# Ordering of the Pool engine's two-step sums for the layer-norm mean and variance, and the shared `pair` and `usum` buffers

A Trainium2 kernel in raw Bass, reviewed for correctness before it was run.

## The reference

~~~python
import math
import jax, jax.numpy as jnp
from jax import lax
import numpy as np
D_MODEL = 2048
BATCH = 1
SEQ = 256
DEPTH = 2
N_MIXERS = 2
N_RET_LAYERS = (DEPTH + 1) // 2
N_POOL_LAYERS = DEPTH // 2
EPS = 1e-6
N_RET_HEADS = 8
RET_QK_DIM = D_MODEL
RET_V_DIM = 2 * D_MODEL
RET_HEAD_QK = RET_QK_DIM // N_RET_HEADS
RET_HEAD_V = RET_V_DIM // N_RET_HEADS
RET_GATE_DIM = RET_V_DIM
RET_IN_COLS = 2 * RET_QK_DIM + RET_V_DIM + RET_GATE_DIM
RET_CHUNK = 128
ROPE_BASE = 10000.0
POOL_WIDTH = 2 * D_MODEL
POOL_WINDOWS = (2, 4, 8, 16)
POOL_GROUPS = len(POOL_WINDOWS)
POOL_GROUP_DIM = POOL_WIDTH // POOL_GROUPS
def rms_norm(x, g):
    xf = x.astype(jnp.float32)
    y = xf * lax.rsqrt(jnp.mean(xf * xf, axis=-1, keepdims=True) + EPS)
    return (y * g.astype(jnp.float32)).astype(x.dtype)
def rope(x, seq_len):
    d = x.shape[-1]
    half = d // 2
    inv = ROPE_BASE ** (-jnp.arange(half, dtype=jnp.float32) / half)
    ang = jnp.arange(seq_len, dtype=jnp.float32)[:, None] * inv[None, :]
    cos = jnp.cos(ang)[None, :, None, :]
    sin = jnp.sin(ang)[None, :, None, :]
    x1, x2 = x[..., :half], x[..., half:]
    return jnp.concatenate([x1 * cos - x2 * sin, x1 * sin + x2 * cos], axis=-1)
def retention_log_decay():
    h = jnp.arange(N_RET_HEADS, dtype=jnp.float32)
    return jnp.log1p(-jnp.exp2(-5.0 - h))
def chunkwise_retention(q, k, v):
    B, S, H, dk = q.shape
    dv = v.shape[-1]
    C = RET_CHUNK
    NC = S // C
    lg = retention_log_decay()
    idx = jnp.arange(C, dtype=jnp.float32)
    diff = idx[:, None] - idx[None, :]
    mask = jnp.where(diff[None] >= 0,
                     jnp.exp(jnp.maximum(diff, 0.0)[None] * lg[:, None, None]), 0.0)
    q_decay = jnp.exp((idx[None, :] + 1.0) * lg[:, None])
    k_decay = jnp.exp((C - 1.0 - idx[None, :]) * lg[:, None])
    chunk_decay = jnp.exp(C * lg)
    def to_chunks(t):
        return t.reshape(B, NC, C, H, t.shape[-1]).transpose(1, 0, 3, 2, 4)
    qc, kc, vc = to_chunks(q), to_chunks(k), to_chunks(v)
    def body(state, inp):
        qi, ki, vi = inp
        scores = jnp.einsum('bhid,bhjd->bhij', qi, ki) * mask[None]
        inner = jnp.einsum('bhij,bhje->bhie', scores, vi)
        cross = jnp.einsum('bhid,bhde->bhie', qi * q_decay[None, :, :, None], state)
        new_state = (chunk_decay[None, :, None, None] * state
                     + jnp.einsum('bhjd,bhje->bhde', ki * k_decay[None, :, :, None], vi))
        return new_state, inner + cross
    state0 = jnp.zeros((B, H, dk, dv), jnp.float32)
    _, out = lax.scan(body, state0, (qc, kc, vc))
    return out.transpose(1, 0, 3, 2, 4).reshape(B, S, H, dv)
def retention_layer(x, g_norm, w_in, gn, w_out):
    B, S, _ = x.shape
    h = rms_norm(x, g_norm)
    p = h @ w_in
    q, k, v, z = jnp.split(p, [RET_QK_DIM, 2 * RET_QK_DIM, 2 * RET_QK_DIM + RET_V_DIM], axis=-1)
    q = rope(q.astype(jnp.float32).reshape(B, S, N_RET_HEADS, RET_HEAD_QK), S)
    k = rope(k.astype(jnp.float32).reshape(B, S, N_RET_HEADS, RET_HEAD_QK), S) * (RET_HEAD_QK ** -0.5)
    v = v.astype(jnp.float32).reshape(B, S, N_RET_HEADS, RET_HEAD_V)
    o = chunkwise_retention(q, k, v)
    mu = jnp.mean(o, axis=-1, keepdims=True)
    var = jnp.mean(jnp.square(o - mu), axis=-1, keepdims=True)
    o = ((o - mu) * lax.rsqrt(var + EPS)).reshape(B, S, RET_V_DIM) * gn.astype(jnp.float32)
    o = o.astype(x.dtype) * jax.nn.silu(z)
    return o @ w_out
def pooling_layer(x, g_norm, w_in, w_grp, b_grp, scale, w_out):
    B, S, _ = x.shape
    h = rms_norm(x, g_norm)
    p = h @ w_in
    u, z = jnp.split(p, [POOL_WIDTH], axis=-1)
    u = u.reshape(B, S, POOL_GROUPS, POOL_GROUP_DIM)
    uf = u.astype(jnp.float32)
    cs = jnp.concatenate([jnp.zeros((B, 1, POOL_GROUPS, POOL_GROUP_DIM), jnp.float32),
                          jnp.cumsum(uf, axis=1)], axis=1)
    t = jnp.arange(S)
    pooled = []
    for gi, w in enumerate(POOL_WINDOWS):
        lo = jnp.maximum(t + 1 - w, 0)
        cnt = jnp.minimum(t + 1, w).astype(jnp.float32)[None, :, None]
        win_sum = cs[:, 1:, gi] - jnp.take(cs[:, :, gi], lo, axis=1)
        pooled.append(win_sum / cnt)
    pooled = jnp.stack(pooled, axis=2)
    mix = (pooled - uf).astype(x.dtype)
    mix = jnp.einsum('bsgc,gcd->bsgd', mix, w_grp) + b_grp
    mix = mix.reshape(B, S, POOL_WIDTH) * scale
    return (mix * jax.nn.silu(z)) @ w_out
def first_inputs(seed: int = 0) -> dict:
    key = jax.random.key(seed)
    ks = jax.random.split(key, 13)
    f32 = jnp.float32
    nr, npl = N_RET_LAYERS, N_POOL_LAYERS
    return {
        "x": jax.random.normal(ks[0], (BATCH, SEQ, D_MODEL), f32),
        "ret_norm": 1.0 + 0.05 * jax.random.normal(ks[1], (nr, D_MODEL), f32),
        "ret_w_in": jax.random.normal(ks[2], (nr, D_MODEL, RET_IN_COLS), f32) * D_MODEL ** -0.5,
        "ret_gn": 1.0 + 0.05 * jax.random.normal(ks[3], (nr, RET_V_DIM), f32),
        "ret_w_out": jax.random.normal(ks[4], (nr, RET_V_DIM, D_MODEL), f32) * RET_V_DIM ** -0.5,
        "pool_norm": 1.0 + 0.05 * jax.random.normal(ks[5], (npl, D_MODEL), f32),
        "pool_w_in": jax.random.normal(ks[6], (npl, D_MODEL, 2 * POOL_WIDTH), f32) * D_MODEL ** -0.5,
        "pool_w_grp": jax.random.normal(ks[7], (npl, POOL_GROUPS, POOL_GROUP_DIM, POOL_GROUP_DIM), f32) * POOL_GROUP_DIM ** -0.5,
        "pool_b_grp": 0.01 * jax.random.normal(ks[8], (npl, POOL_GROUPS, POOL_GROUP_DIM), f32),
        "pool_scale": 1.0 + 0.1 * jax.random.normal(ks[9], (npl, POOL_WIDTH), f32),
        "pool_w_out": jax.random.normal(ks[10], (npl, POOL_WIDTH, D_MODEL), f32) * POOL_WIDTH ** -0.5,
        "final_norm": 1.0 + 0.05 * jax.random.normal(ks[11], (D_MODEL,), f32),
    }
def first_block(x, ret_norm, ret_w_in, ret_gn, ret_w_out, pool_norm, pool_w_in,
              pool_w_grp, pool_b_grp, pool_scale, pool_w_out, final_norm):
    h = x
    for i in range(DEPTH):
        j = i // N_MIXERS
        if i % N_MIXERS == 0:
            h = h + retention_layer(h, ret_norm[j], ret_w_in[j], ret_gn[j], ret_w_out[j])
        else:
            h = h + pooling_layer(h, pool_norm[j], pool_w_in[j], pool_w_grp[j],
                                  pool_b_grp[j], pool_scale[j], pool_w_out[j])
    return rms_norm(h, final_norm)
DEPTH_2 = 1
CHUNK = 64
PLE_DIM = 256
DN_HEADS = 16
DN_HEAD_DIM = 128
DN_WIDTH = DN_HEADS * DN_HEAD_DIM
SHORT_CONV = 4
CONV_CH = D_MODEL
CONV_KERNEL = 31
N_BRANCHES = 2
IN_SIZES = (3 * DN_WIDTH,
            DN_WIDTH,
            DN_HEADS,
            DN_HEADS,
            2 * CONV_CH,
            CONV_CH,
            N_BRANCHES * D_MODEL)
IN_COLS = sum(IN_SIZES)
def _split_points():
    return np.cumsum(np.array(IN_SIZES))[:-1].tolist()
def rmsnorm(x, g):
    xf = x.astype(jnp.float32)
    y = xf * lax.rsqrt(jnp.mean(xf * xf, axis=-1, keepdims=True) + EPS)
    return (y * g.astype(jnp.float32)).astype(x.dtype)
def layernorm(x, g, b):
    xf = x.astype(jnp.float32)
    mu = jnp.mean(xf, axis=-1, keepdims=True)
    var = jnp.mean(jnp.square(xf - mu), axis=-1, keepdims=True)
    y = (xf - mu) * lax.rsqrt(var + EPS)
    return (y * g.astype(jnp.float32) + b.astype(jnp.float32)).astype(x.dtype)
def l2norm(x):
    return x * lax.rsqrt(jnp.sum(x * x, axis=-1, keepdims=True) + EPS)
def causal_depthwise_conv(x, w):
    K = w.shape[0]
    xp = jnp.pad(x, ((0, 0), (K - 1, 0), (0, 0)))
    return lax.conv_general_dilated(
        xp, w[:, None, :].astype(x.dtype), window_strides=(1,), padding='VALID',
        dimension_numbers=('NWC', 'WIO', 'NWC'), feature_group_count=x.shape[-1])
def gated_delta_chunked(q, k, v, g, beta):
    B, S, H, Dk = q.shape
    nc = S // CHUNK
    def to_chunks(t):
        t = t.reshape((B, nc, CHUNK, H) + t.shape[3:])
        return jnp.moveaxis(t, 3, 1)
    q, k, v = to_chunks(q) * (Dk ** -0.5), to_chunks(k), to_chunks(v)
    g, beta = to_chunks(g), to_chunks(beta)
    gc = jnp.cumsum(g, axis=-1)
    idx = jnp.arange(CHUNK)
    causal = idx[:, None] >= idx[None, :]
    strict = idx[:, None] > idx[None, :]
    decay = jnp.exp(jnp.where(causal, gc[..., :, None] - gc[..., None, :], -jnp.inf))
    kb = k * beta[..., None]
    A = jnp.einsum('bhnid,bhnjd->bhnij', kb, k) * decay * strict
    eye = jnp.eye(CHUNK, dtype=jnp.float32)
    T = lax.linalg.triangular_solve(eye + A, jnp.broadcast_to(eye, A.shape),
                                    left_side=True, lower=True, unit_diagonal=True)
    u = jnp.einsum('bhnij,bhnjd->bhnid', T, v * beta[..., None])
    w = jnp.einsum('bhnij,bhnjd->bhnid', T, kb * jnp.exp(gc)[..., None])
    qk = jnp.einsum('bhnid,bhnjd->bhnij', q, k) * decay
    q_dec = q * jnp.exp(gc)[..., None]
    g_last = gc[..., -1]
    k_end = k * jnp.exp(g_last[..., None] - gc)[..., None]
    xs = tuple(jnp.moveaxis(t, 2, 0) for t in (u, w, qk, q_dec, k_end, g_last))
    def step(Sst, inp):
        u_n, w_n, qk_n, qd_n, ke_n, gl_n = inp
        v_new = u_n - jnp.einsum('bhid,bhde->bhie', w_n, Sst)
        o = jnp.einsum('bhid,bhde->bhie', qd_n, Sst) + jnp.einsum('bhij,bhje->bhie', qk_n, v_new)
        Sst = Sst * jnp.exp(gl_n)[..., None, None] + jnp.einsum('bhid,bhie->bhde', ke_n, v_new)
        return Sst, o
    S0 = jnp.zeros((B, H, Dk, v.shape[-1]), jnp.float32)
    _, o = lax.scan(step, S0, xs)
    return jnp.transpose(o, (1, 0, 3, 2, 4)).reshape(B, S, H, v.shape[-1])
def second_inputs(seed: int = 0) -> dict:
    key = jax.random.key(seed)
    ks = jax.random.split(key, 24)
    f32 = jnp.float32
    nrm = lambda k, shape, s: jax.random.normal(k, shape, f32) * s
    gain = lambda k, shape: 1.0 + 0.05 * jax.random.normal(k, shape, f32)
    dt = jnp.exp(jax.random.uniform(ks[7], (DEPTH_2, DN_HEADS), f32, np.log(1e-3), np.log(1e-1)))
    return {
        "x": nrm(ks[0], (BATCH, SEQ, D_MODEL), 1.0),
        "p": nrm(ks[1], (DEPTH_2, BATCH, SEQ, PLE_DIM), 1.0),
        "g_pre": gain(ks[2], (DEPTH_2, D_MODEL)),
        "w_in": nrm(ks[3], (DEPTH_2, D_MODEL, IN_COLS), D_MODEL ** -0.5),
        "b_gate": nrm(ks[4], (DEPTH_2, N_BRANCHES * D_MODEL), 0.02),
        "w_conv_qkv": nrm(ks[5], (DEPTH_2, SHORT_CONV, 3 * DN_WIDTH), SHORT_CONV ** -0.5),
        "a_log": jnp.log(jax.random.uniform(ks[6], (DEPTH_2, DN_HEADS), f32, 1.0, 16.0)),
        "dt_bias": dt + jnp.log(-jnp.expm1(-dt)),
        "g_dn_out": gain(ks[8], (DEPTH_2, DN_HEAD_DIM)),
        "w_dw": nrm(ks[9], (DEPTH_2, CONV_KERNEL, CONV_CH), CONV_KERNEL ** -0.5),
        "b_dw": nrm(ks[10], (DEPTH_2, CONV_CH), 0.02),
        "ln_g": gain(ks[11], (DEPTH_2, CONV_CH)),
        "ln_b": nrm(ks[12], (DEPTH_2, CONV_CH), 0.02),
        "w_br_a": nrm(ks[13], (DEPTH_2, DN_WIDTH, D_MODEL), DN_WIDTH ** -0.5),
        "w_br_b": nrm(ks[14], (DEPTH_2, CONV_CH, D_MODEL), CONV_CH ** -0.5),
        "w_out": nrm(ks[15], (DEPTH_2, D_MODEL, D_MODEL), D_MODEL ** -0.5),
        "g_post": gain(ks[16], (DEPTH_2, D_MODEL)),
        "w_ple_gate": nrm(ks[17], (DEPTH_2, D_MODEL, D_MODEL), D_MODEL ** -0.5),
        "w_ple_proj": nrm(ks[18], (DEPTH_2, PLE_DIM, D_MODEL), PLE_DIM ** -0.5),
        "g_ple": gain(ks[19], (DEPTH_2, D_MODEL)),
    }
def second_block(x, p, g_pre, w_in, b_gate, w_conv_qkv, a_log, dt_bias, g_dn_out, w_dw, b_dw,
              ln_g, ln_b, w_br_a, w_br_b, w_out, g_post, w_ple_gate, w_ple_proj, g_ple):
    B, S, _ = x.shape
    f32 = jnp.float32
    for i in range(DEPTH_2):
        h = rmsnorm(x, g_pre[i])
        proj = h @ w_in[i]
        qkv, z_a, b_raw, a_raw, glu_in, z_b, gate_logits = jnp.split(proj, _split_points(), axis=-1)
        qkv = jax.nn.silu(causal_depthwise_conv(qkv, w_conv_qkv[i]))
        q, k, v = jnp.split(qkv, 3, axis=-1)
        heads = lambda t: t.reshape(B, S, DN_HEADS, DN_HEAD_DIM).astype(f32)
        q, k, v = l2norm(heads(q)), l2norm(heads(k)), heads(v)
        beta = jax.nn.sigmoid(b_raw.astype(f32))
        g_log = -jnp.exp(a_log[i].astype(f32)) * jax.nn.softplus(a_raw.astype(f32) + dt_bias[i].astype(f32))
        o_a = gated_delta_chunked(q, k, v, g_log, beta)
        o_a = rmsnorm(o_a, g_dn_out[i]).reshape(B, S, DN_WIDTH).astype(x.dtype) * jax.nn.silu(z_a)
        y_a = o_a @ w_br_a[i]
        u = jax.nn.glu(glu_in, axis=-1)
        u = causal_depthwise_conv(u, w_dw[i]) + b_dw[i]
        u = jax.nn.silu(layernorm(u, ln_g[i], ln_b[i])) * jax.nn.silu(z_b)
        y_b = u @ w_br_b[i]
        gate_a, gate_b = jnp.split(jax.nn.sigmoid(gate_logits + b_gate[i]), N_BRANCHES, axis=-1)
        mixed = (gate_a * y_a + gate_b * y_b) @ w_out[i]
        x = x + rmsnorm(mixed, g_post[i])
        e = p[i] @ w_ple_proj[i]
        x = x + rmsnorm(jax.nn.sigmoid(x @ w_ple_gate[i]) * e, g_ple[i])
    return x
def setup_inputs(seed=0):
    out = dict(first_inputs(seed))
    for name, value in second_inputs(seed + 1).items():
        if name != "x":
            out[name + "_2"] = value
    return out
def reference(
    x, ret_norm, ret_w_in, ret_gn, ret_w_out, pool_norm, pool_w_in, pool_w_grp, pool_b_grp,
    pool_scale, pool_w_out, final_norm, p_2, g_pre_2, w_in_2, b_gate_2, w_conv_qkv_2, a_log_2,
    dt_bias_2, g_dn_out_2, w_dw_2, b_dw_2, ln_g_2, ln_b_2, w_br_a_2, w_br_b_2, w_out_2,
    g_post_2, w_ple_gate_2, w_ple_proj_2, g_ple_2,
):
    x = first_block(
        x, ret_norm, ret_w_in, ret_gn, ret_w_out, pool_norm, pool_w_in, pool_w_grp, pool_b_grp,
        pool_scale, pool_w_out, final_norm,
    )
    return second_block(
        x, p_2, g_pre_2, w_in_2, b_gate_2, w_conv_qkv_2, a_log_2, dt_bias_2, g_dn_out_2, w_dw_2,
        b_dw_2, ln_g_2, ln_b_2, w_br_a_2, w_br_b_2, w_out_2, g_post_2, w_ple_gate_2,
        w_ple_proj_2, g_ple_2,
    )
_drawn_inputs = setup_inputs
def setup_inputs(seed=0):
    import zlib
    import numpy as np
    out = dict(_drawn_inputs(seed))
    spreads = {}
    factors = {'pool_b_grp': 8.0, 'b_gate_2': 8.0, 'b_dw_2': 3.751, 'ln_g_2': 2.978, 'ln_b_2': 8.0}
    for name, (base, spread) in spreads.items():
        noise = np.random.default_rng([zlib.crc32(name.encode()), seed]).standard_normal(out[name].shape)
        drawn = base * np.exp(spread * noise) if base else spread * noise
        out[name] = __import__('jax').numpy.asarray(drawn.astype(out[name].dtype))
    for name, factor in factors.items():
        out[name] = (out[name] * factor).astype(out[name].dtype)
    return out
~~~

## The kernel before

This version failed with a data race:

~~~text
RaceCondition: Single-core race (core 0)
WRITE(pair) without proper synchronization with prior op READ(pair) which is Pool instruction #330, but this WRITE is only synchronized with Pool instructions through #329.
Prior Instruction I-1249 :  PL TensorTensor wait:S[sum_sb]>=1 out=[dt.float32@usum_set:[[512, 128], [1, 512]]] in=[dt.float32@usum_set:[[512, 128], [1, 512]], dt.float32@pair_set:[[512, 128], [1, 512]]] op=AluOpType.add  update:S[sum_sb]++1
Current Instruction I-1256 :  PL TensorTensor wait:S[long_tap3]>=93 out=[dt.float32@pair_set:[[512, 128], [1, 512]]] in=[dt.float32@uT_set+2048:[[4096, 128], [1, 512]], dt.float32@uT_set+2560:[[4096, 128], [1, 512]]] op=AluOpType.add  update:S[pair_sb]++1
~~~

Parts that the change does not touch are left out, as marked.

~~~python
from contextlib import ExitStack
import concourse.bass as bass
import numpy as np
from concourse import mybir
F32 = mybir.dt.float32
F32R = mybir.dt.float32r
ALU = mybir.AluOpType
ACT = mybir.ActivationFunctionType
AX = mybir.AxisListType
P = 128
SEQ = 256
NT = SEQ // P
DM = 2048
EPS = 1e-6
NB = 512
QT = NB // P
KPC = 2
RING = 4
K16 = DM // (KPC * P)
K32 = 2 * K16
RET_HEADS = 8
RET_QK = DM // RET_HEADS
HALF = RET_QK // 2
RET_V = 2 * DM
POOL_WINDOWS = (2, 4, 8, 16)
GROUPS = len(POOL_WINDOWS)
GDIM = 2 * DM // GROUPS
DN_HEADS = 16
HG = 4
TAPS = 4
LONG = 31
BLK = 32
ROWS = BLK // 4
LV = 34
TRI, REC = 5, 5
M1, TU, M2, UP, FIN = range(1, TRI + 1)
VN0, ST, R1, VN1, O1 = range(1, REC + 1)
R_PER, R_N = 3 * K16, RET_HEADS
RO_PER, RO_N = 2 * K32, 2
P_PER, P_N = 4 * K16 + 2 * (GDIM // (KPC * P)), GROUPS
D_PER, D_N = 4 * K16, 4
G_PER, G_N = 5 * K16, 4
Y_PER, Y_N = 2 * K16, 4
O_PER, O_N = 2 * K16, 2
E_PER = 4
R_AT = 0
RO_AT = R_AT + R_PER * R_N
P_AT = RO_AT + RO_PER * RO_N
PO_AT = P_AT + P_PER * P_N
D_AT = PO_AT + RO_PER * RO_N
G_AT = D_AT + D_PER * D_N
Y_AT = G_AT + G_PER * G_N
O_AT = Y_AT + Y_PER * Y_N
E_AT = O_AT + O_PER * O_N
PG_AT = E_AT + E_PER
CHUNKS = PG_AT + O_PER * O_N
LN_AT = 14
LN_VAR = LN_AT + 6
C_RN = 0
C_GN = C_RN + 16
C_PN = C_GN + 32
C_PS = C_PN + 16
C_PRE = C_PS + 32
C_DN = C_PRE + 16
C_LNG = C_DN + 1
C_LNB = C_LNG + 16
C_BDW = C_LNB + 16
C_WIN = C_BDW + 16
C_END = C_WIN + GROUPS * NT
T_N1, T_R, T_N2, T_P, T_N3, T_D, T_Y, T_X3 = 0, 4, 12, 16, 24, 28, 32, 36
M_N1, M_N2, M_FN, M_N3, M_POST, M_PLE = range(6)
def build(nc, dram):
    with ExitStack() as outer:
        sem_of = {}
        def sem(name):
            if name not in sem_of:
                sem_of[name] = outer.enter_context(nc.semaphore(name))
            return sem_of[name]
        def sb(stack, name, shape, dt=F32):
            return stack.enter_context(nc.sbuf_tensor(name, shape, dt))
# ... lines 81 to 83 left out
        H = sb(outer, "H", [P, NT, DM])
# ... lines 85 to 97 left out
        PS = outer.enter_context(nc.psum_tensor("PS", [P, 8, NB], F32))
        with ExitStack() as s:
            XS = sb(s, "XS", [P, NT, DM])
# ... lines 101 to 213 left out
        cum_rows = nc.dram_tensor("cum_rows", [NT, DN_HEADS, P], F32).ap()
        diag_in = nc.dram_tensor("diag_in", [P // BLK, NT * HG, BLK, BLK], F32).ap()
        diag_out = nc.dram_tensor("diag_out", [P // BLK, NT * HG, BLK, BLK], F32).ap()
# ... lines 217 to 241 left out
            sem(n) for n in "dn_in conv0_sb conv_tap kqv_sb dt_sub dt_sb sq_sb sqn_sb rk_sb".split())
        scratch_out, dt_in, xn_in, u_in = (sem(n) for n in "scratch_out dt_in xn_in u_in".split())
        inv_t, inv_done, esq_sb = (sem(n) for n in "inv_t inv_done esq_sb".split())
        k_ps, kn_sb, kb_sb, kt_ps, kt_sb, a_ps, a_sb, t0_sb, tri_ps, m1_sb, tu_sb, iu_sb, fin_sb = (
            sem(n) for n in ("k_ps kn_sb kb_sb kt_ps kt_sb a_ps a_sb t0_sb tri_ps m1_sb tu_sb iu_sb "
                             "fin_sb").split())
        q_ps, qk_ps, qk_sb, v_ps, vb_sb, ke_sb, rec_ps, rec_sb, vb1_sb, o1_sb = (
            sem(n) for n in "q_ps qk_ps qk_sb v_ps vb_sb ke_sb rec_ps rec_sb vb1_sb o1_sb".split())
        o1s_sb, osq_sb, omean_sb, ors_sb, zd_sb, od_sb = (
            sem(n) for n in "o1s_sb osq_sb omean_sb ors_sb zd_sb od_sb".split())
        g_in, bg_in, sgb_sb, g_read, wl_set, zb_sb, gate_add, ga_sb, fn_t2 = (
            sem(n) for n in "g_in bg_in sgb_sb g_read wl_set zb_sb gate_add ga_sb fn_t2".split())
        long_tap = [sem(f"long_tap{c}") for c in range(QT)]
        mean_ps, mean_sb, uc_sb, usq_sb, usq_ps, pair_sb, sum_sb, std_sb, un_sb, us_sb, ub_sb, ub_hi, ub_lo = (
            sem(n) for n in ("mean_ps mean_sb uc_sb usq_sb usq_ps pair_sb sum_sb std_sb un_sb us_sb ub_sb ub_hi "
                             "ub_lo").split())
        gb_sb, yt_sb, ym_sb, mo_sb, tail_in, mp_sb, eb_sb, sp_sb, es_sb, ep_sb, out_sb = (
            sem(n) for n in ("gb_sb yt_sb ym_sb mo_sb tail_in mp_sb eb_sb sp_sb es_sb "
                             "ep_sb out_sb").split())
        def half(bank, c):
            return PS[:, bank + c // 2, (c % 2) * SEQ:(c % 2 + 1) * SEQ]
        def heads(bank):
            return PS[:, bank:bank + 2].rearrange("p t (h n) -> p t h n", h=HG)
        def even_blocks(v):
            return v.rearrange("p t (b two m) -> p (t b) two m", two=2, m=BLK)[:, :, 0]
        def flat(v):
            return v[:].rearrange("p t h n -> p t (h n)")
        def scalar_of(v, i, t, h):
            return v[:, t, bass.ds(i * HG + h, 1)]
        def done(eng, q, j):
            eng.wait_ge(multiplied, q * RING + (RING + j + 1))
        @block.sync
        def _(sp):
            sp.dma_start(con[:], dram["con"]).then_inc(con_in, 16)
            x = dram["x"].rearrange("(t p) n -> p t n", p=P)
            def chunk(q, s):
                sp.wait_ge(lo_done, q * RING + (s + 1))
                sp.dma_start(raw[:, s].rearrange("p k n -> p (k n)"), dram["stream"][q * RING + s]).then_inc(raw_in[s], 16)
            for u in range(4):
                sp.dma_start(H[:, :, u * NB:(u + 1) * NB], x[:, :, u * NB:(u + 1) * NB]).then_inc(x_in[u], 16)
                if u == 0:
                    sp.dma_start(cols[:], dram["cols"]).then_inc(con_in, 16)
                chunk(0, u)
            with sp.Fori(1, (D_AT + 2 * RING) // RING) as i:
                for s in range(RING):
                    chunk(i, s)
            def decays_in(i):
                for t in range(NT):
                    rows = cum_rows[t:t + 1, bass.ds(i * HG, HG)].rearrange("a h n -> a (h n)")
                    sp.dma_start(dT[:, t].rearrange("p h n -> p (h n)"),
                                 rows.to_broadcast([P, NB])).then_inc(dt_in, 16)
            def delta_dma(i, first):
                q = i * (D_PER // RING) + (D_AT // RING + 2)
                for j in range(D_PER):
                    chunk(q + j // RING, j % RING)
                    if not first and j == 2:
                        sp.wait_ge(qk_sb, i)
                        decays_in(i)
                    if first and j == 11:
                        sp.wait_ge(cum_sb, 3)
                        sp.dma_start(cum_rows.rearrange("t h n -> (t h) n"), cumT[:]).then_inc(scratch_out, 16)
                        sp.wait_ge(scratch_out, 16)
                        decays_in(i)
                    if j == 14:
                        sp.wait_ge(kb_sb, i + 1)
                        sp.dma_start(xi[:], dram["eye"]).then_inc(xn_in, 16)
                    if j == 17:
                        sp.wait_ge(a_sb, i + 1)
                        for b in range(P // BLK):
                            cut = slice(b * BLK, (b + 1) * BLK)
                            sp.dma_start(diag_in[b].rearrange("m r c -> r m c"),
                                         aT[cut].rearrange("p t h n -> p (t h) n")[:, :, cut]).then_inc(scratch_out, 16)
                    if j == 18:
                        sp.wait_ge(scratch_out, i * 128 + 80)
                        for r in range(P // BLK):
                            sp.dma_start(xn[r * BLK:(r + 1) * BLK],
                                         diag_in.rearrange("b m r c -> (b m) (r c)")).then_inc(xn_in, 16)
                    if j == LV - 4:
                        sp.wait_ge(inv_done, i + 1)
                        for r in range(P // BLK):
                            rows = diag_out.rearrange("b m (o r) c -> r (b m) o c", r=P // BLK)[r]
                            sp.dma_start(rows, xi[r * BLK:(r + 1) * BLK]).then_inc(scratch_out, 16)
                    if j == LV - 3:
                        sp.wait_ge(scratch_out, i * 128 + 144)
                        for b in range(P // BLK):
                            cut = slice(b * BLK, (b + 1) * BLK)
                            sp.dma_start(iU[cut].rearrange("p t h n -> p (t h) n")[:, :, cut],
                                         diag_out[b].rearrange("m r c -> r m c")).then_inc(u_in, 16)
            delta_dma(0, True)
            with sp.Fori(1, D_N) as i:
                delta_dma(i, False)
            with sp.Fori(G_AT // RING + 2, CHUNKS // RING) as i:
                for s in range(RING):
                    chunk(i, s)
            out = dram["out"].rearrange("(t p) n -> p t n", p=P)
            for u in range(4):
                sp.wait_ge(out_sb, NT * (u + 1))
                sp.dma_start(out[:, :, u * NB:(u + 1) * NB], eb[:, :, u * NB:(u + 1) * NB]).then_inc(stored, 16)
            sp.wait_ge(stored, 4 * 16)
        @block.gpsimd
        def _(pool):
            nc.gpsimd.memset(mhalf[:], -0.5).then_inc(const_set, 1)
            nc.gpsimd.memset(epsilon[:], EPS).then_inc(const_set, 1)
            pool.wait_ge(const_set, 2)
            pool.wait_ge(hi_done, RING)
            pool.dma_start(rot[:], dram["rot"]).then_inc(rot_in, 16)
            pool.dma_start(dmask[:], dram["dmask"]).then_inc(rot_in, 16)
            def row_scale(use):
                pool.wait_ge(row_sum, use + 1)
                nc.gpsimd.tensor_scalar(ms[:, use], ssq[:, use], 1.0 / DM, EPS, ALU.mult, ALU.add).then_inc(row_ms, 1)
                pool.wait_ge(row_ms, use + 1)
                nc.gpsimd.tensor_tensor(rstd[:, use], ms[:, use], mhalf[:, 0:NT], ALU.pow).then_inc(row_rstd, 1)
            row_scale(M_N1)
            with pool.Fori(0, R_N) as i:
                pool.wait_ge(bst_done, i * (2 * NT) + 2 * NT)
                nc.gpsimd.tensor_tensor(rvar[:], mv[:, :, 1], epsilon[:, 0:NT], ALU.add).then_inc(rrs_done, 1)
                pool.wait_ge(rrs_done, i * 2 + 1)
                nc.gpsimd.tensor_tensor(rrs[:], rvar[:], mhalf[:, 0:NT], ALU.pow).then_inc(rrs_done, 1)
            pool.wait_ge(row_sq[M_N2], 8)
            pool.dma_start(pM[:], dram["pm"][0]).then_inc(pm_in, 16)
            row_scale(M_N2)
            def bias(i):
                pool.wait_ge(mix_hi, i * 4 + 4)
                pool.dma_start(pB[:], dram["pool_b"][i].to_broadcast([P, GDIM])).then_inc(pb_in, 16)
            bias(0)
            with pool.Fori(1, P_N) as i:
                pool.wait_ge(pb_used, i)
                pool.dma_start(pM[:], dram["pm"][i]).then_inc(pm_in, 16)
                bias(i)
            pool.wait_ge(t_ps, (T_P + 8) * 2)
            pool.dma_start(row[:], dram["final_norm"].to_broadcast([P, DM])).then_inc(row_in, 16)
            row_scale(M_FN)
            pool.wait_ge(row_sum, M_N3 + 1)
            pool.wait_ge(row_rstd, M_FN + 1)
            nc.gpsimd.tensor_tensor(ms[:, M_N3], ssq[:, M_N3], rstd[:, M_FN], ALU.mult).then_inc(fn_t, 1)
            pool.wait_ge(fn_t, 1)
            nc.gpsimd.tensor_tensor(ms[:, M_N3], ms[:, M_N3], rstd[:, M_FN], ALU.mult).then_inc(fn_t, 1)
            pool.wait_ge(fn_t, 2)
            nc.gpsimd.tensor_scalar(ms[:, M_N3], ms[:, M_N3], 1.0 / DM, EPS, ALU.mult, ALU.add).then_inc(row_ms, 1)
            pool.wait_ge(row_ms, M_N3 + 1)
            nc.gpsimd.tensor_tensor(rstd[:, M_N3], ms[:, M_N3], mhalf[:, 0:NT], ALU.pow).then_inc(row_rstd, 1)
            pool.wait_ge(row_rstd, M_N3 + 1)
            nc.gpsimd.tensor_tensor(both[:], rstd[:, M_N3], rstd[:, M_FN], ALU.mult).then_inc(both_done, 1)
            pool.dma_start(wbr[:], dram["w_ba"]).then_inc(ba_in, 16)
            pool.dma_start(dtb[:], dram["dt_bias"].to_broadcast([P, DN_HEADS])).then_inc(ba_in, 16)
            pool.dma_start(alog[:], dram["a_log"].to_broadcast([P, DN_HEADS])).then_inc(ba_in, 16)
            pool.dma_start(wcv[:], dram["w_conv"]).then_inc(dn_in, 16)
            pool.dma_start(fold[:], dram["fold"]).then_inc(ba_in, 16)
            def eight(v):
                return v.rearrange("p t h -> p (t h)")
            def inverse(i):
                x = xn.rearrange("p (r c) -> p r c", c=BLK)
                pool.wait_ge(xn_in, i * 80 + 80)
                for n in range(BLK - 1):
                    rows, width = n // 4 + 1, BLK - 1 - n
                    at = i * (2 * BLK - 2) + 2 * n
                    if n:
                        pool.wait_ge(inv_t, at)
                    term = xt[:, 0:rows * width].rearrange("p (r c) -> p r c", c=width)
                    nc.gpsimd.tensor_tensor(term, xi[:, 0:rows, n:n + 1].to_broadcast([P, rows, width]),
                                            x[:, n:n + 1, n + 1:].to_broadcast([P, rows, width]),
                                            ALU.mult).then_inc(inv_t, 1)
                    pool.wait_ge(inv_t, at + 1)
                    ins = nc.gpsimd.tensor_tensor(xi[:, 0:rows, n + 1:], xi[:, 0:rows, n + 1:], term, ALU.add)
                    ins.then_inc(inv_t, 1)
                pool.wait_ge(inv_t, (i + 1) * (2 * BLK - 2))
                pool.sem_inc(inv_done, 1)
            def out_scale(i):
                pool.wait_ge(omean_sb, i * 2 + 2)
                nc.gpsimd.tensor_tensor(eight(oms[:, 2]), eight(oms[:, 1]), mhalf[:, 0:8], ALU.pow).then_inc(ors_sb, 1)
            for i in range(D_N):
                if i:
                    out_scale(i - 1)
                else:
                    pool.wait_ge(beta_sb, 1)
                pool.wait_ge(sqn_sb, i * 2 + 1)
                nc.gpsimd.tensor_scalar(eight(rk[:, 0]), eight(sqn[:, 0]), EPS, None, ALU.add).then_inc(rk_sb, 1)
                pool.wait_ge(rk_sb, i * 3 + 1)
                nc.gpsimd.tensor_tensor(eight(rk[:, 1]), eight(rk[:, 0]), mhalf[:, 0:8], ALU.pow).then_inc(rk_sb, 1)
                pool.wait_ge(rk_sb, i * 3 + 2)
                nc.gpsimd.tensor_tensor(rkb[:], rk[:, 1], beta[:, :, i * HG:(i + 1) * HG], ALU.mult).then_inc(rk_sb, 1)
                pool.wait_ge(kt_ps, i + 1)
                pool.wait_ge(ke_sb, i + 1)
                nc.gpsimd.memset(iU[:], 0.0)
                inverse(i)
                pool.wait_ge(sqn_sb, i * 2 + 2)
                nc.gpsimd.tensor_scalar(eight(esq[:]), eight(sqn[:, 1]), EPS, P * EPS, ALU.add,
                                        ALU.mult).then_inc(esq_sb, 1)
            pool.wait_ge(tri_ps, D_N * TRI)
            pool.dma_start(wdw[:], dram["w_long"]).then_inc(g_in, 16)
            nc.gpsimd.memset(up[:, :, 0:LONG - 1], 0.0).then_inc(const_set, 1)
            pool.dma_start(bg[:], dram["b_gate"][0].to_broadcast([P, NB])).then_inc(bg_in, 16)
            out_scale(D_N - 1)
            def gate_bias(n):
                pool.wait_ge(gate_add, n)
                pool.dma_start(bg[:], dram["b_gate"][n].to_broadcast([P, NB])).then_inc(bg_in, 16)
            def add_tiles(n, tiles, to, first):
                if first:
                    nc.gpsimd.tensor_tensor(to, tiles[:, 0:2], tiles[:, 2:4], ALU.add).then_inc(sum_sb, 1)
                    return
                nc.gpsimd.tensor_tensor(pair[:], tiles[:, 0:2], tiles[:, 2:4], ALU.add).then_inc(pair_sb, 1)
                pool.wait_ge(pair_sb, n)
                pool.wait_ge(sum_sb, n)
                nc.gpsimd.tensor_tensor(to, to, pair[:], ALU.add).then_inc(sum_sb, 1)
            def group_sum(u):
                for c in range(QT):
                    pool.wait_ge(long_tap[c], (u + 1) * LONG)
                add_tiles(u, uT[:, 4 * u:4 * u + 4], usum[:], u == 0)
            def square_sum(u):
                pool.wait_ge(usq_sb, u + 1)
                if u == 0:
                    pool.wait_ge(mean_ps, 1)
                squared = ln_tmp[u % 2].rearrange("p (c n) -> p c n", c=4)
                if u == 0:
                    nc.gpsimd.tensor_tensor(usum[:], squared[:, 0:2], squared[:, 2:4], ALU.add).then_inc(sum_sb, 1)
                    return
                nc.gpsimd.tensor_tensor(pair[:], squared[:, 0:2], squared[:, 2:4], ALU.add).then_inc(pair_sb, 1)
                pool.wait_ge(pair_sb, G_N - 1 + u)
                pool.wait_ge(sum_sb, G_N + u)
                nc.gpsimd.tensor_tensor(usum[:], usum[:], pair[:], ALU.add).then_inc(sum_sb, 1)
            for u in range(G_N):
                gate_bias(u + 1)
                group_sum(u)
            gate_bias(G_N + 1)
            square_sum(0)
            gate_bias(G_N + 2)
            for u in range(1, 4):
                square_sum(u)
            gate_bias(G_N + 3)
            pool.wait_ge(t_ps, (T_Y + Y_N) * 2)
            pool.dma_start(pT[:], dram["pT"]).then_inc(tail_in, 16)
            pool.dma_start(rpost[:], dram["g_post"].to_broadcast([P, DM])).then_inc(tail_in, 16)
            pool.dma_start(rple[:], dram["g_ple"].to_broadcast([P, DM])).then_inc(tail_in, 16)
            row_scale(M_POST)
            row_scale(M_PLE)
        @block.scalar
        def _(act):
            def split_hi(q, j):
                s = j % RING
                act.wait_ge(raw_in[s], q * 16 + 16 * (j // RING + 1))
                act.wait_ge(multiplied, q * RING + (j + 1))
                nc.scalar.copy(whi[:, s], raw[:, s]).then_inc(hi_done, 1)
            def t_split_hi(use, dst, kt, scale, bank=6):
                for c in range(QT):
                    act.wait_ge(t_ps, use * 2 + (c // 2 + 1))
                    to = dst[:, bass.ds(kt + c, 1), :].rearrange("p a n -> p (a n)")
                    if scale is None:
                        nc.scalar.copy(to, half(bank, c)).then_inc(t_hi, 1)
                    else:
                        nc.scalar.activation(to, half(bank, c), ACT.Copy,
                                             scale=cols[:, bass.ds(scale(c), 1)]).then_inc(t_hi, 1)
            def squares(use, b, src, to):
                for t in range(NT):
                    if b:
                        act.wait_ge(row_sq[use], NT * (b - 1) + t + 1)
                    nc.scalar.activation(to[:, t], src[:, t], ACT.Square,
                                         accum_out=part[:, use, t, b:b + 1]).then_inc(row_sq[use], 1)
            def quarter(v, b):
                return v[:, :, b * NB:(b + 1) * NB]
            def by_token(to, bank, func, use, sem_to):
                for t in range(NT):
                    ins = nc.scalar.activation(to[:, t], PS[:, bank + t], func, scale=rstd[:, use, t:t + 1])
                ins.then_inc(sem_to, 1)
            nc.scalar.preload_act_table(ACT.Silu)
            act.wait_ge(con_in, 32)
            def norm1(u):
                t_split_hi(T_N1 + u, aH, 4 * u, lambda c: C_RN + 4 * u + c, 6 - 2 * (u % 2))
            norm1(0)
            split_hi(0, 0)
            norm1(1)
            for j in range(1, RING):
                split_hi(0, j)
            def head_tail(i):
                t_split_hi(i + T_R, oH, i * QT, lambda c: i * QT + (C_GN + c))
            def head(i, first):
                q = i * (R_PER // RING) + R_AT // RING
                for j in range(R_PER):
                    split_hi(q, j + RING)
                    if first and j in (1, 3):
                        norm1((j + 3) // 2)
                    if first and j == 4:
                        for b in range(4):
                            squares(M_N1, b, quarter(H, b), XS[:, :, b * NB:(b + 1) * NB])
                    if not first and j == 1:
                        head_tail(i - 1)
                    if j == 11:
                        act.wait_ge(qkT_ps, i + 1)
                        nc.scalar.copy(qkT[:].rearrange("p a h n -> p (a h n)"),
                                       PS[:, 6:8].rearrange("p b n -> p (b n)")).then_inc(qkT_sb, 1)
                    if j == 15:
                        done(act, q, j)
                        act.wait_ge(row_rstd, M_N1 + 1)
                        by_token(vH, 2, ACT.Copy, M_N1, v_sb)
                    if j == 16:
                        act.wait_ge(sT_sb, i * 3 + 1)
                        nc.scalar.copy(sTH[:], sT).then_inc(v_sb, 1)
                done(act, q, R_PER - 1)
                by_token(zR, 4, ACT.Silu, M_N1, z_sb)
            head(0, True)
            with act.Fori(1, R_N) as i:
                head(i, False)
            for b in range(4):
                q = (RO_AT + b * K32) // RING
                for j in range(K32):
                    split_hi(q, j + RING)
                    if b == 0 and j == 1:
                        head_tail(R_N - 1)
                    if b and j == 2:
                        t_split_hi(T_N2 + b - 1, aH, 4 * (b - 1), lambda c: C_PN + 4 * (b - 1) + c)
                act.wait_ge(h_out, 2 + b + 1)
                squares(M_N2, b, quarter(H, b), junk[:, 0])
            def group(i, first):
                q = i * (P_PER // RING) + P_AT // RING
                for j in range(P_PER):
                    split_hi(q, j + RING)
                    if j == 1:
                        if first:
                            t_split_hi(T_N2 + 3, aH, 12, lambda c: C_PN + 12 + c)
                        else:
                            group_tail(i - 1, 1)
                    if j in (7, 15):
                        done(act, q, j)
                        b = j // 8
                        act.wait_ge(row_rstd, M_N2 + 1)
                        by_token(pUH[:, :, b * NB:(b + 1) * NB], 2 * b, ACT.Copy, M_N2, pu_sb)
                    if j == 16:
                        act.wait_ge(pm_in, i * 16 + 16)
                        nc.scalar.copy(pMH[:], pM[:]).then_inc(pu_sb, 1)
                    if j == 19:
                        for b in range(4):
                            act.wait_ge(mix_ps, i * 4 + (b + 1))
                            nc.scalar.copy(mH[:, 2 * b:2 * b + 2].rearrange("p a n -> p (a n)"),
                                           PS[:, 4 + b]).then_inc(mix_hi, 1)
                    if j in (23, 31):
                        done(act, q, j)
                        b = j // 8 - 2
                        by_token(pZ[:, :, b * NB:(b + 1) * NB], 2 * b, ACT.Silu, M_N2, pz_sb)
                    if j == 38:
                        group_tail(i, 0)
            def group_tail(i, w):
                t_split_hi(i * 2 + (T_P + w), oH, i * 8 + 4 * w, lambda c: i * 8 + (C_PS + 4 * w + c))
            group(0, True)
            with act.Fori(1, P_N) as i:
                group(i, False)
            for b in range(4):
                q = (PO_AT + b * K32) // RING
                for j in range(K32 - 1):
                    split_hi(q, j + RING)
                    if b == 0 and j == 1:
                        group_tail(P_N - 1, 1)
                if b < 3:
                    split_hi(q, K32 - 1 + RING)
                act.wait_ge(h_out, 2 + 4 + b + 1)
                squares(M_FN, b, quarter(H, b), junk[:, 0])
                act.wait_ge(fn_t2, b + 1)
                squares(M_N3, b, quarter(H if b < 3 else XS, b), junk[:, 1])
            split_hi(q, K32 - 1 + RING)
            def norm3(u):
                t_split_hi(T_N3 + u, aH, 4 * u, lambda c: C_PRE + 4 * u + c, 6 - 2 * (u % 2))
            norm3(0)
            norm3(1)
            def decays():
                act.wait_ge(ad_sb, 1)
                nc.scalar.activation(beta[:], PS[:, 5, 0:64].rearrange("p (t n) -> p t n", t=NT)[:, :, 0:DN_HEADS],
                                     ACT.Sigmoid).then_inc(beta_sb, 1)
                nc.scalar.activation(sp1[:], ad[:], ACT.Abs).then_inc(sp_a, 1)
                act.wait_ge(sp_a, 1)
                nc.scalar.activation(sp1[:], sp1[:], ACT.Exp, scale=-1.0).then_inc(sp_a, 1)
                act.wait_ge(sp_a, 2)
                nc.scalar.activation(sp1[:], sp1[:], ACT.Ln, bias=1.0).then_inc(sp_a, 1)
            act.sem_inc(zb_sb, 1)
            def copy_heads(to, bank, wait, after, value):
                act.wait_ge(wait, value)
                nc.scalar.copy(to[:].rearrange("p t h n -> p t (h n)"), PS[:, bank:bank + 2]).then_inc(after, 1)
            o = oD[:].rearrange("p t (h n) -> p t h n", h=HG)
            def low(v):
                return v[:].rearrange("p t h n -> p (t h) n")[:, :, 0:P // 2]
            def delta_late(i, n):
                if n == LV:
                    act.wait_ge(tri_ps, i * TRI + M1)
                    act.wait_ge(sqn_sb, i * 2 + 2)
                    nc.scalar.copy(even_blocks(flat(gm)), even_blocks(PS[:, 4:6])).then_inc(m1_sb, 1)
                if n == LV + 2:
                    act.wait_ge(tri_ps, i * TRI + M2)
                    nc.scalar.copy(low(gm), PS[:, 4:6].rearrange("p t (h n) -> p (t h) n", n=P)[:, :, 0:P // 2]
                                   ).then_inc(m1_sb, 1)
                    act.wait_ge(tri_ps, i * TRI + UP)
                    nc.scalar.copy(iU[:].rearrange("p t h n -> p (t h n)"), PS[:, 6:8].rearrange("p b n -> p (b n)")).then_inc(iu_sb, 1)
                if n == LV + 4:
                    act.wait_ge(rec_ps, i * REC + VN0)
                    nc.scalar.copy(vn[:, 0].rearrange("p h n -> p (h n)"), PS[:, 7]).then_inc(rec_sb, 1)
                if n == LV + 5:
                    act.wait_ge(rec_ps, i * REC + ST)
                    nc.scalar.copy(st.rearrange("p h n -> p (h n)"), PS[:, 4]).then_inc(rec_sb, 1)
                if n == LV + 6:
                    act.wait_ge(rec_ps, i * REC + R1)
                    for h in range(HG):
                        nc.scalar.activation(o[:, 1, h], heads(6)[:, 0, h], ACT.Copy,
                                             scale=scalar_of(ecum, i, 1, h)).then_inc(o1_sb, 1)
                    nc.scalar.copy(oD[:, 0], PS[:, 7]).then_inc(o1_sb, 1)
                if n == LV + 7:
                    act.wait_ge(rec_ps, i * REC + VN1)
                    nc.scalar.copy(vn[:, 1].rearrange("p h n -> p (h n)"), PS[:, 4]).then_inc(rec_sb, 1)
                if n == LV + 9:
                    act.wait_ge(o1s_sb, i + 1)
                    nc.scalar.activation(qk[:].rearrange("p t h n -> p t (h n)"), oD[:], ACT.Square).then_inc(osq_sb, 1)
                if n == LV + 13:
                    t_split_hi(i + T_D, oaH, i * QT, lambda c: C_DN)
            def conv_first(i, y):
                for c in range(HG):
                    w = wcv[:, bass.ds(i * (HG * TAPS) + ((1, 0, 2)[y] * 16 * TAPS + c * TAPS + TAPS - 1), 1)]
                    nc.scalar.activation(yD[:, c], half(2 * (y % 2), c), ACT.Copy, scale=w).then_inc(conv0_sb, 1)
            def delta(i, first):
                q = i * (D_PER // RING) + D_AT // RING
                for j in range(D_PER):
                    split_hi(q, j + RING)
                    if first and j in (1, 3):
                        norm3((j + 3) // 2)
                    if first and j == 4:
# ... lines 661 to 729 left out
            gated(0, True)
            with act.Fori(1, G_N) as i:
                gated(i, False)
            def gate_b(b):
                act.wait_ge(gate_add, b + (G_N + 1))
                to = (sg, sg1)[b % 2]
                nc.scalar.activation(to[:], to[:], ACT.Sigmoid).then_inc(gb_sb, 1)
            def branch_tail(b):
                t_split_hi(b + T_Y, oaH, b * QT, None, 2 * b)
            for j in range(8 * K16):
                split_hi(Y_AT // RING, j + RING)
                if j == LN_AT:
                    for u in range(4):
                        act.wait_ge(uc_sb, u + 1)
                        if u > 1:
                            act.wait_ge(sum_sb, G_N + u - 1)
                        nc.scalar.activation(ln_tmp[u % 2], uT[:, 4 * u:4 * u + 4].rearrange("p c n -> p (c n)"),
                                             ACT.Square).then_inc(usq_sb, 1)
# ... lines 748 to 801 left out
        def _(dve):
# ... lines 803 to 1168 left out
            OWN = 20
# ... lines 1170 to 1203 left out
            gated(0, True)
            with dve.Fori(1, G_N) as i:
                gated(i, False)
            def join(b, bank, gate):
# ... lines 1208 to 1215 left out
            for j in range(8 * K16):
                split_lo(Y_AT // RING, j + RING)
                while k < LONG and (k - OWN) * (LN_AT - 1) < (j + 1) * (LONG - OWN):
                    tap(G_N - 1, k)
                    k += 1
                if j == LN_AT:
# ... lines 1222 to 1254 left out
                if j in (LN_AT + 1, LN_AT + 2):
                    b = j - LN_AT - 1
                    done(dve, Y_AT // RING, b * K16 + K16 - 1)
                    add_bias(2 * b, (sg, sg1)[b], G_N + b)
                if j > 4 * K16 and j % K16 == 0:
                    b = j // K16 - 5
                    done(dve, Y_AT // RING, j - 1)
                    join(b, 2 * b, (sg, sg1)[b % 2])
                    if b < 2:
                        add_bias(2 * b + 4, (sg, sg1)[b], G_N + 2 + b)
                if j in (5 * K16 + 2, 6 * K16 + 2, 7 * K16 + 2):
                    branch_tail(j // K16 - 5)
# ... lines 1267 to 1324 left out
        def _(pe):
# ... lines 1326 to 1636 left out
            gated(0, True)
            with pe.Fori(1, G_N) as i:
                gated(i, False)
            def branch_tail(b):
# ... lines 1641 to 1643 left out
            for j in range(8 * K16):
                b, k, last = j // K16, (j % K16) * KPC, j % K16 == K16 - 1
                if k == 0:
                    if b < 2:
                        pe.wait_ge(g_read, G_N * 3 + (2 + b))
                    elif b == 2:
                        pe.wait_ge(zb_sb, G_N + 1)
                    elif b == 3:
                        pe.wait_ge(mean_sb, 2)
                    else:
                        pe.wait_ge(gate_add, G_N + (b - 3))
                    if b == 4:
                        pe.wait_ge(ub_lo, 4)
# ... lines 1657 to 1660 left out
                if j == LN_AT - 1:
                    pe.wait_ge(sum_sb, G_N)
                    for n in range(2):
                        ins = mm(PS[:, 6, 0:SEQ], ones, usum[:, n], start=n == 0, stop=n == 1)
                    ins.then_inc(mean_ps, 1)
                if j == LN_VAR:
                    pe.wait_ge(sum_sb, G_N + 4)
                    for n in range(2):
                        ins = mm(PS[:, 7, 0:SEQ], ones, usum[:, n], start=n == 0, stop=n == 1)
# ... lines 1670 to 1789 left out
def kernel(**inputs):
# ... lines 1791 to 1794 left out
    for name, a in arrays_of(inputs).items():
        arrays[f"in_{name}"] = a
        dram[name] = nc.dram_tensor(f"in_{name}", a.shape, mybir.dt.from_np(a.dtype), kind="ExternalInput").ap()
    dram["out"] = nc.dram_tensor("out_0", (SEQ, DM), F32, kind="ExternalOutput").ap()
# ... lines 1799 to 1802 left out
~~~

## The change

The Pool engine adds the tiles of the long convolution, and later their squares, into `usum` through a scratch tile `pair`, so that TensorE needs only two matmuls against `ones` for each statistic. The detector reported that `pair` was rewritten while the previous addition could still be reading it. The change takes the wait on `sum_sb` ahead of the write of `pair` in both helpers, so each write follows the addition that last read the scratch tile. The values computed and the semaphore counts stay as they were.

~~~diff
--- before.py
+++ after.py
@@ -438,11 +438,11 @@
             def add_tiles(n, tiles, to, first):
                 if first:
                     nc.gpsimd.tensor_tensor(to, tiles[:, 0:2], tiles[:, 2:4], ALU.add).then_inc(sum_sb, 1)
                     return
+                pool.wait_ge(sum_sb, n)
                 nc.gpsimd.tensor_tensor(pair[:], tiles[:, 0:2], tiles[:, 2:4], ALU.add).then_inc(pair_sb, 1)
                 pool.wait_ge(pair_sb, n)
-                pool.wait_ge(sum_sb, n)
                 nc.gpsimd.tensor_tensor(to, to, pair[:], ALU.add).then_inc(sum_sb, 1)
             def group_sum(u):
                 for c in range(QT):
                     pool.wait_ge(long_tap[c], (u + 1) * LONG)
@@ -454,11 +454,11 @@
                 squared = ln_tmp[u % 2].rearrange("p (c n) -> p c n", c=4)
                 if u == 0:
                     nc.gpsimd.tensor_tensor(usum[:], squared[:, 0:2], squared[:, 2:4], ALU.add).then_inc(sum_sb, 1)
                     return
+                pool.wait_ge(sum_sb, G_N + u)
                 nc.gpsimd.tensor_tensor(pair[:], squared[:, 0:2], squared[:, 2:4], ALU.add).then_inc(pair_sb, 1)
                 pool.wait_ge(pair_sb, G_N - 1 + u)
-                pool.wait_ge(sum_sb, G_N + u)
                 nc.gpsimd.tensor_tensor(usum[:], usum[:], pair[:], ALU.add).then_inc(sum_sb, 1)
             for u in range(G_N):
                 gate_bias(u + 1)
                 group_sum(u)
~~~

## The check

The check is the build for the chip, then a run in the instruction-level simulator with its race detector on. The run must end, and the outputs must be finite and agree with the reference within bounds. The ways it can end:

A. it passes
B. a data race: two accesses to the same memory (SBUF, PSUM or DRAM) that nothing orders, a PSUM bank conflict among them
C. a semaphore race: a wait that different increments can meet, or an increment or clear that is not ordered with a wait and can change what the wait sees
D. deadlock or hang: instructions wait on each other for ever, whether the build finds the cycle, the simulator stops, or the run times out
E. NaN or inf turns up in an output or on the way
F. wrong values: finite, but they differ from the reference by more than the check allows
G. a read of memory that was never written or still holds another tile's data, or an access out of bounds
H. the build refuses the kernel: no space, an operand or instruction that the hardware rules do not allow, or a check of the builder such as low-precision accumulation
I. the chip stops the program with an error

## The review, before the run

**The reported race on `pair`.** In `add_tiles`, `pool.wait_ge(sum_sb, n)` now stands before the write.
- For u = 1, 2, 3 the waits are 1, 2, 3. `sum_sb` equals u once the addition of group u−1 has completed, so the last reader of `pair` is finished.
- In `square_sum`, u = 1, 2, 3 wait for 5, 6, 7. Value 5 comes from `square_sum(0)`, which follows the last group addition (value 4) through `mean_ps`.
- The later `usum` addition still inherits the `sum_sb` wait through Pool's program order, and it waits on `pair_sb` for its new operand. The reported race is closed.

**Counts.** `pair_sb` reaches 3 in the group phase and 6 in the square phase, which matches `n` and `G_N - 1 + u`. `sum_sb` reaches 4 and then 8, which matches the PE waits `G_N` and `G_N + 4`. Only Pool is seen to increment either one.

**`usum`.** PE reads it at `LN_AT - 1` after `sum_sb >= 4`. `square_sum(0)` overwrites it only after `mean_ps >= 1`. Safe.

**`ln_tmp`.** ACT rewrites half 0 after `sum_sb >= 5` and half 1 after 6. Both values come after Pool's reads of those halves. Safe as data.

**Long taps.** `(k - OWN) * (LN_AT - 1) < (j + 1) * (LONG - OWN)` completes k = 30 at j = 11. `group_sum(3)` can therefore finish before PE needs it at j = 13.

**Progress in the Y stage: the place that deserves the least trust.** With LN_AT = 14, K16 = 8 and RING = 4:
1. ACT at j = 14 runs `split_hi(Y_AT // RING, j + RING)`, so chunk 18 is its last one. It then enters the square loop. u = 0 and u = 1 need only `uc_sb`. At u = 2 it stops on `act.wait_ge(sum_sb, G_N + u - 1)`, that is `sum_sb >= 5`.
2. The fifth increment comes from `square_sum(0)`. Ahead of it in Pool's program is `gate_bias(G_N + 1)`, which runs `pool.wait_ge(gate_add, n)` with n = 5.
3. The four gated groups bring `gate_add` to 4. PE's wait `G_N + (b - 3)` before reusing bank 0 at b = 4, and ACT's `b + (G_N + 1)` in `gate_b`, both indicate that the fifth increment is `add_bias(0, sg, G_N)`. DVE issues that under `if j in (LN_AT + 1, LN_AT + 2)`, so at j = 15.
4. DVE's j = 15 begins with `split_lo(Y_AT // RING, j + RING)`, which is chunk 19. The low part is the remainder after the high part, so it must wait for the high part of chunk 19. ACT produces that only at its own j = 15, after the square loop.

The cycle is: ACT waits for `sum_sb`, Pool waits for `gate_add`, DVE waits for `hi_done`, and DVE's wait needs ACT. Two `ln_tmp` halves give ACT only two squares of slack, and u = 2 needs the third. PE cannot break the cycle, since it also lacks chunk 19 and does not increment `gate_add`.

The body of `split_lo` is left out, so its wait on `hi_done` is inferred from the split itself and from the ring. The earlier run stopped at `long_tap3 >= 93`, which is group 2. It never reached this point, so that failure is no evidence against the cycle. The change moves waits only inside the helpers and leaves the order of `gate_bias` and `square_sum` as it was.

**Other suspicions.**
- The `bg` reload follows `gate_add`, so the previous bias has been consumed.
- Shapes are unchanged: two SEQ-wide tiles make [128, 512].
- The order of the fp32 additions is unchanged, so the numerics do not move.
- No operand of these Pool instructions is in PSUM, which GpSimd cannot access (the Trainium skill, "PSUM — Partial Sum Buffer").
- A further race in the parts left out remains possible before j = 14.

Chances: A 0.12, B 0.10, C 0.02, D 0.70, E 0.01, F 0.02, G 0.01, H 0.01, I 0.01.

Forecast: D.

## The result

The version deadlocked.

~~~text
DeadlockException: Deadlock detected!
simulate(): machine quiescent with 42 timeline(s) still parked — deadlock:
  core 0 I-1271: parked on SemWait { wait: SyncWait { sync_type: semaphore, id: 218, ant_name: Some("gate_add"), wait_mode: sem_ge_imm, wait_value: Some(5), wait_reg: None }, receive_overhead_ns: 8 }
  core 0 I-15680: parked on DeviceAcquire { device: Engine { engine: PE, component: WAIT_STAGE }, role: OTHER, parts: DeviceParts { mask: 65535, mode: 0 } }
  core 0 I-15680: parked on SemWait { wait: SyncWait { sync_type: semaphore, id: 111, ant_name: Some("lo_done"), wait_mode: sem_ge_imm, wait_value: Some(792), wait_reg: None }, receive_overhead_ns: 29 }
  core 0 I-15681: parked on DeviceAcquire { device: Engine { engine: PE, component: WAIT_STAGE }, role: OTHER, parts: DeviceParts { mask: 65535, mode: 0 } }
  core 0 I-15682: parked on DeviceAcquire { device: Engine { engine: PE, component: WAIT_STAGE }, role: OTHER, parts: DeviceParts { mask: 65535, mode: 0 } }
  core 0 I-15683: parked on DeviceAcquire { device: Engine { engine: PE, component: WAIT_STAGE }, role: OTHER, parts: DeviceParts { mask: 65535, mode: 0 } }
  core 0 I-15684: parked on DeviceAcquire { device: Engine { engine: PE, component: WAIT_STAGE }, role: OTHER, parts: DeviceParts { mask: 65535, mode: 0 } }
  core 0 I-15685: parked on DeviceAcquire { device: Engine { engine: PE, component: WAIT_STAGE }, role: OTHER, parts: DeviceParts { mask: 65535, mode: 0 } }
  core 0 I-15686: parked on DeviceAcquire { device: Engine { engine: PE, component: WAIT_STAGE }, role: OTHER, parts: DeviceParts { mask: 65535, mode: 0 } }
  core 0 I-15687: parked on DeviceAcquire { device: Engine { engine: PE, component: WAIT_STAGE }, role: OTHER, parts: DeviceParts { mask: 65535, mode: 0 } }
  core 0 I-15696: parked on DeviceAcquire { device: Engine { engine: PE, component: WAIT_STAGE }, role: OTHER, parts: DeviceParts
~~~

## The repair

A later version passed the same check. Against the failing version:

~~~diff
--- before.py
+++ after.py
@@ -456,23 +456,24 @@
                     nc.gpsimd.tensor_tensor(usum[:], squared[:, 0:2], squared[:, 2:4], ALU.add).then_inc(sum_sb, 1)
                     return
                 pool.wait_ge(sum_sb, G_N + u)
                 nc.gpsimd.tensor_tensor(pair[:], squared[:, 0:2], squared[:, 2:4], ALU.add).then_inc(pair_sb, 1)
                 pool.wait_ge(pair_sb, G_N - 1 + u)
                 nc.gpsimd.tensor_tensor(usum[:], usum[:], pair[:], ALU.add).then_inc(sum_sb, 1)
             for u in range(G_N):
                 gate_bias(u + 1)
                 group_sum(u)
+            square_sum(0)
+            square_sum(1)
             gate_bias(G_N + 1)
-            square_sum(0)
+            square_sum(2)
+            square_sum(3)
             gate_bias(G_N + 2)
-            for u in range(1, 4):
-                square_sum(u)
             gate_bias(G_N + 3)
             pool.wait_ge(t_ps, (T_Y + Y_N) * 2)
             pool.dma_start(pT[:], dram["pT"]).then_inc(tail_in, 16)
             pool.dma_start(rpost[:], dram["g_post"].to_broadcast([P, DM])).then_inc(tail_in, 16)
             pool.dma_start(rple[:], dram["g_ple"].to_broadcast([P, DM])).then_inc(tail_in, 16)
             row_scale(M_POST)
             row_scale(M_PLE)
         @block.scalar
         def _(act):
~~~

## Why

**Where the run stands.** Pool is parked on `gate_add` >= 5. That is `gate_bias(G_N + 1)`, the call right after the group loop. All calls of `add_tiles` have therefore been issued and the waits moved there have been passed; those moved in `square_sum` have not been reached.

PE is parked on `lo_done` >= 792. The constants give Y_AT = 768. The load of chunk m waits for `lo_done` >= m + 1, and the very first load already waits for 1. With a ring of four slots, the count is taken to start RING = 4 ahead (the lines that do this are left out). Chunk m split is then worth m + 5, so 792 is chunk 787 = 768 + 19, which is Y chunk 19.

**The cycle, each engine in code order.**
- **Pool:** `gate_bias(G_N + 1)` stands before `square_sum(0)`. The first waits for `gate_add` >= 5. The second makes the fifth increment of `sum_sb`.
- **ACT:** at j = 14, `split_hi` takes chunk 18. The loop over four squares follows, and `split_hi` of chunk 19 comes only at j = 15. Squares 0 and 1 need no sum. Square 2 runs `act.wait_ge(sum_sb, G_N + u - 1)`, which is 5.
- **DVE:** at j = 15, `split_lo` of chunk 19 stands before `add_bias(2 * b, (sg, sg1)[b], G_N + b)` with b = 0, which is taken to bring `gate_add` to 5 (its body is left out; the waits for 5 in `gate_b` and on PE fit).

So Pool waits for DVE's `add_bias`, DVE waits for ACT's high part of chunk 19, and ACT waits for Pool's `square_sum(0)`. PE is a victim. It has passed the mean matmuls at j = 13 and is parked for the low part of chunk 19.

**The change under review did not make this.** It moves waits inside the two helpers and leaves the order of the calls alone. The earlier run stopped at a Pool instruction waiting for `long_tap3` >= 93, which is group 2, so it ended before this point.

**The repair.** `square_sum(0)` and `square_sum(1)` now stand before `gate_bias(G_N + 1)`. They supply `sum_sb` 5 and 6, which are what squares 2 and 3 wait for. ACT can then finish its loop with no bias added, go on to chunk 19 and release DVE, which lets Pool past the bias wait.

Both moves are needed. Square 3 waits for 6, and the failing order had `square_sum(1)` behind `gate_bias(G_N + 2)` as well. Moving only the first would, by the same lines, stop one square later (not run).

This cures the cycle and does not hide it: no wait is dropped and the counts are unchanged.

Placing `square_sum(2)` and `square_sum(3)` ahead of `gate_bias(G_N + 2)` is not needed for this cycle by the printed lines. No ACT wait in the loop needs values 7 or 8, and PE wants 8 only at j = 20. Leaving those two calls behind that bias wait was not run separately. The waits on `sum_sb` inside the helpers stay as the change put them.

**Not settled.** The tool text is cut off before any ACT or DVE entry that can be recognised. The bodies of `split_lo`, `add_bias` and DVE's block at j = 14 are left out. DVE may be parked in `split_lo` of chunk 19 or still inside that block. That it waits for the high part is inferred. The missing value 792 shows only that the low part of chunk 19 was not finished.

## On a chip

The same cycle would hang a chip, because each wait depends on an instruction queued behind another engine's wait. The Trainium skill, "Debugging Trainium Hangs", lists an unsatisfiable set of semaphore waits as a cause of kernel hangs. This rests on that page and the code; no chip run is shown.

## The review in hindsight

The review was right on letter and cause. The deciding step was to count ACT's slack: "Two `ln_tmp` halves give ACT only two squares of slack, and u = 2 needs the third." It set this against Pool's program order, with `gate_bias(G_N + 1)` ahead of `square_sum(0)`. It named chunk 19 as what PE would lack, and `lo_done` >= 792 is that chunk. It also refused to read the earlier race as proof that the later code could progress, which the run bore out.

It stopped at square 2. The same reading shows that square 3 needs `square_sum(1)`, which stood behind `gate_bias(G_N + 2)` too, so a cure by reordering Pool's calls must put both ahead of `gate_bias(G_N + 1)`. Its inference about `split_lo` was marked as one, and it still is one.

## What to carry to other kernels

When a race is fixed, follow each engine past the point where the last run stopped, because that run did not exercise the waits beyond it. Where an engine loops over a small set of buffers inside its main stream, count how many trips it can make before it needs another engine. Then look at what stands ahead of the release in that engine's program order. A wait for an unrelated service, such as a bias reload, placed ahead of the release can close a cycle although every count matches.
